# A change to a kernel

A Trainium2 kernel in Tile. Each change is traced through the code before it is run; then its result is given, and at the end why.

## The inputs

From the reference program:

~~~python
D_MODEL = 1024
BATCH = 1
SEQ = 512
DEPTH = 1
D_MIX = D_MODEL
DIFF_WIDTH = D_MIX // 2
DIFF_HEADS = 4
DIFF_QK_DIM = 64
DIFF_V_DIM = DIFF_WIDTH // DIFF_HEADS
NSA_WIDTH = D_MIX - DIFF_WIDTH
NSA_HEADS = 8
NSA_HEAD_DIM = NSA_WIDTH // NSA_HEADS
NSA_KV_HEADS = 2
NSA_GROUP = NSA_HEADS // NSA_KV_HEADS
CMP_BLOCK = 32
CMP_STRIDE = 16
CMP_HIDDEN = 256
SEL_BLOCK = 64
SEL_TOPK = 8
N_LOCAL_BLOCKS = 2
FORCE_BONUS = 1000.0
WINDOW = 512
Q_BLOCK = 128
SEL_Q_BLOCK = 32
RMS_EPS = 1e-6
NEG_BIG = -1e30
COL_DIFF_Q = DIFF_HEADS * 2 * DIFF_QK_DIM
COL_DIFF_K = DIFF_HEADS * 2 * DIFF_QK_DIM
COL_DIFF_V = DIFF_WIDTH
COL_DIFF_Z = DIFF_WIDTH
COL_NSA_Q = NSA_WIDTH
COL_NSA_KV = 6 * NSA_KV_HEADS * NSA_HEAD_DIM
COL_NSA_Z = NSA_WIDTH
COL_NSA_GATE = 3 * NSA_HEADS
IN_COLS = COL_DIFF_Q + COL_DIFF_K + COL_DIFF_V + COL_DIFF_Z + COL_NSA_Q + COL_NSA_KV + COL_NSA_Z + COL_NSA_GATE
D_CONV = 512
CONV_K = 3
N_HEADS = 8
HEAD_DIM = 64
D_ATTN = N_HEADS * HEAD_DIM
N_IDX_HEADS = 8
def setup_inputs(seed=0):
    out = dict(first_inputs(seed))
    for name, value in second_inputs(seed + 1).items():
        if name != "x":
            out[name + "_2"] = value
    return out
def setup_inputs(seed=0):
    import zlib
    import numpy as np
    out = dict(_drawn_inputs(seed))
    spreads = {}
    factors = {'norm_g': 2.673,
     'diff_q_norm_g': 4.71,
     'diff_k_norm_g': 5.756,
     'diff_lambda_q1': 34.09,
     'diff_lambda_k2': 3.112,
     'diff_subln_g': 4.824,
     'nsa_q_norm_g': 8.0,
     'nsa_k_norm_g': 8.0,
     'cmp_pos': 3.667,
     'cmp_b1': 8.0,
     'g_mix_2': 2.696,
     'b_gate_2': 8.0,
     'g_ffn_2': 11.792,
     'g_final_2': 7.745,
     'rel_bias_2': 3.434}
    for name, (base, spread) in spreads.items():
        noise = np.random.default_rng([zlib.crc32(name.encode()), seed]).standard_normal(out[name].shape)
        drawn = base * np.exp(spread * noise) if base else spread * noise
        out[name] = __import__('jax').numpy.asarray(drawn.astype(out[name].dtype))
    for name, factor in factors.items():
        out[name] = (out[name] * factor).astype(out[name].dtype)
    return out
~~~

## The kernel

This version passes the check below. Parts that the changes do not touch are left out, as marked.

~~~python
import contextlib
import heapq
import math
import concourse.bass as bass
import concourse.tile as tile
from concourse import mybir
from concourse.masks import make_identity
F32 = mybir.dt.float32
F32R = mybir.dt.float32r
AF = mybir.ActivationFunctionType
OP = mybir.AluOpType
AX = mybir.AxisListType.X
P = 128
# ... lines 14 to 21 left out
LAG = {"hid": 6000, "qr": 7500, "kr": 4000, "q": 6000, "k": 11000, "nk": 9500, "i": 6500, "h": 8000, "pc": 7500, "od": 4000, "or": 3000}
FILL = {"b": 900, "c0": 1200, "c1": 2800, "d0": 2000, "d1": 2000, "d2": 500, "d3": 100, "i": 1100, "n0": 1000, "n1": 600, "n2": 1000, "n3": 5100, "t": 1900}
WAHEAD, LOADS, DNS = 3, 6, 4000.0
# ... lines 25 to 35 left out
BUFS = {"k8": 13, "k4": 16, "k2": 19, "kh": 4, "sm": 28}
def span(i):
    return (i + 1) * P
class Kernel:
# ... lines 40 to 51 left out
        self.after = None
# ... lines 53 to 63 left out
    def t(self, cls, shape, dt=F32, name="w"):
        return self.pool.tile(shape, dt, name=name, tag=cls, bufs=BUFS[cls])
# ... lines 66 to 80 left out
    def defer(self, ns, fn, tag=None):
        heapq.heappush(self.pending, (self.clock + ns, self.serial, tag, fn))
        self.serial += 1
    def flush(self, tag=None):
        was, self.busy = self.busy, True
        while True:
            due = [e for e in self.pending if tag is None or e[2] == tag]
            if not due:
                break
            e = min(due, key=lambda e: e[:2])
            self.pending.remove(e)
            heapq.heapify(self.pending)
            e[3]()
        self.busy = was
# ... lines 95 to 118 left out
        while self.tails if fn is None else fn in self.tails:
# ... lines 120 to 128 left out
    def ensure(self, *tags):
        for tag in tags:
            while tag not in self.done:
                assert self.step() or tag in self.done, tag
            self.drain(tag) if DRAIN else self.flush(tag)
# ... lines 134 to 153 left out
    def unit(self, srcs, nk, n, cls="k4", ns=5160.0):
        self.units.append((srcs, nk, n, cls, ns))
    def _load(self):
        srcs, nk, n, cls, _ = self.units[self.loaded]
        raw = self.t(cls, [P, nk, n], F32, "raw")
        for c0, ap in srcs:
            self.nc.sync.dma_start(raw[:, :, c0:c0 + ap.shape[-1]], ap)
        self.raws[self.loaded] = raw
        self.loaded += 1
    def _split(self):
        _, nk, n, cls, _ = self.units[self.split]
        raw = self.raws.pop(self.split)
        hi = self.t(cls, [P, nk, n], F32R, "whi")
        lo = self.t(cls, [P, nk, n], F32R, "wlo")
        self.nc.scalar.copy(hi, raw)
        every = POOL[self.phase]
        (self.nc.gpsimd if every and self.split % every == 0 else self.nc.vector).tensor_tensor(
            lo, raw, hi.bitcast(F32), op=OP.subtract)
# ... lines 172 to 189 left out
def krows(w, k0, nk, c0, n):
    return w[k0 * P:(k0 + nk) * P, c0:c0 + n].rearrange("(k p) n -> p k n", p=P)
# ... lines 192 to 203 left out
def build(tc, pool, psum, dram, h):
    nc = tc.nc
    K = Kernel(tc, pool, psum, dram, h)
    t, ps, defer, tick = K.t, K.ps, K.defer, K.tick
    V, A, G = nc.vector, nc.scalar, nc.gpsimd
# ... lines 209 to 212 left out
    wg, wu, wd = h["w_ffn_gate_2"][0], h["w_ffn_up_2"][0], h["w_ffn_down_2"][0]
# ... lines 214 to 220 left out
    def copy(eng, o, i):
        if eng is A:
            A.copy(o, i)
        else:
            eng.tensor_copy(o, i)
# ... lines 226 to 231 left out
    def gen_ii(tag, lhs, w, cols, n, parts, evac, packed=True, wr=None, beside=(), cls="k4", ns=5160.0):
        for k0, nk in parts:
            srcs, c = [], 0
            for c0, m in cols:
                srcs.append((c, krows(w, (wr or 0) + k0, nk, c0, m)))
                c += m
            K.unit(srcs, nk, n, cls, ns)
            for piece in beside:
                piece.load()
        per = 2 if packed else 1
        def gen():
            banks = None
            for pi, (k0, nk) in enumerate(parts):
# ... lines 245 to 248 left out
                for tt in range(NT):
                    a, bank = tt % per, banks[tt // per]
                    for k in range(nk):
                        K.mm3(bank[:, a, :], lhs(k0 + k, tt), (wh[:, k, :], wl[:, k, :]),
# ... lines 253 to 261 left out
    def gen_i(tag, rhs, w, tiles, evac, nk=8, base=0):
        per = 8 // nk
        groups = [tiles[a:a + per] for a in range(0, len(tiles), per)]
        for grp in groups:
            c0 = base + grp[0] * P
            K.unit([(0, krows(w, 0, nk, c0, P * len(grp)))], nk, P * len(grp))
# ... lines 268 to 282 left out
    def gen_tt(tag, lhs, w, nk, evac, per=1, cls="k4"):
        blocks = parts_of(nk, per)
        for k0, n in blocks:
            K.unit([(0, krows(w[0], w[1] + k0, n, 0, D))], n, D, cls)
        def gen():
            held = [K.take() for _ in blocks]
            for tt in range(NT):
                banks = [ps([P, T], name="acc") for _ in range(2)]
                for c in range(2):
                    s = slice(c * T, (c + 1) * T)
                    for (k0, n), (wh, wl) in zip(blocks, held):
                        for k in range(n):
                            K.mm3(banks[c], lhs(k0 + k, tt), (wh[:, k, s], wl[:, k, s]),
                                  k0 + k == 0, k0 + k == nk - 1)
# ... lines 297 to 329 left out
    def lhs_of(name):
        def f(k, tt):
            a = S[name]
            if K.pending:
                K.flush((name, tt))
# ... lines 335 to 337 left out
    def rhs_of(name):
        def f(k):
            a = S[name]
            for tt in range(NT if K.pending else 0):
                K.flush((name, tt))
            return a[0][k // 4][:, k % 4, :], a[1][k // 4][:, k % 4, :]
        return f
    xin = [t("k4", [P, D], F32, "xt") for _ in range(NT)]
    gB1 = t("k4", [P, D], F32, "gB")
# ... lines 347 to 379 left out
    def constants():
# ... lines 381 to 393 left out
        for c, nm in enumerate(("q1", "k1", "q2", "k2")):
            nc.sync.dma_start(lmb[:, c, :], bcast(h["diff_lambda_" + nm][0], 64))
# ... lines 396 to 404 left out
        V.tensor_scalar(maskc, dist, 0.0, NEG, op0=OP.is_gt, op1=OP.mult)
# ... lines 406 to 408 left out
        V.tensor_scalar(cmask, cmask, 0.0, NEG, op0=OP.is_gt, op1=OP.mult)
        V.tensor_scalar(rowok, rowok, 31.0, None, op0=OP.is_ge)
# ... lines 411 to 422 left out
    def relative_rows():
        nc.sync.dma_start(rbT, h["rel_bias_2"].rearrange("b h -> h b"))
        rel = t("k4", [P, 640], F32, "rel")[0:8]
# ... lines 426 to 446 left out
    def cls(n):
        return "k4" if n > 4 else "k2"
    def pair_split(src, n):
        q = t(cls(n), [P, n, 2, 64], F32R, "qs")
        A.copy(q[:, :, 0, :], src)
        V.tensor_sub(q[:, :, 1, :], src, f32(q[:, :, 0, :]))
# ... lines 453 to 460 left out
    def heads_T(src, n, t0, put, wait, tag):
        def go():
            for a in range(n):
                for eng, dst, srcs in put(a):
# ... lines 465 to 467 left out
                    copy(eng, dst[:, :, (t0 + a) * P:(t0 + a + 1) * P], f32(pt))
            tick()
        defer(wait, go, tag)
    def q_evac(dst, qrow, extra=None):
        def evac(t0, n, bank):
# ... lines 473 to 478 left out
            def go():
# ... lines 480 to 483 left out
                heads_T(qs, n, t0, lambda a: [(A, S[dst], [qs[:, 4 * a + c] for c in range(4)])], LAG["q"], dst)
            defer(LAG["qr"], go, dst)
        return evac
    def dk_evac(u):
        def evac(t0, n, bank):
            view = bank.rearrange("p a (c d) -> p (a c) d", d=64)
            r = head_rms(view, 8)
            R = t("k2", [P, 8, 64], F32, "R")
            G.tensor_tensor(R, GD[:, None, :].to_broadcast([P, 8, 64]), r[:, :, None].to_broadcast([P, 8, 64]),
                            op=OP.mult)
            def go():
# ... lines 495 to 497 left out
                heads_T(None, n, t0, lambda a: [(A, S["dKd%d" % u], [kh[:, 4 * a + c] for c in range(4)]),
                                                (V, S["dKl%d" % u], [kl[:, 4 * a + c] for c in range(4)])],
                        LAG["k"], "dk%d" % u)
            defer(LAG["kr"], go, "dk%d" % u)
# ... lines 502 to 511 left out
        V.tensor_scalar(ex, ex, 1.0, None, op0=OP.add)
        V.reciprocal(gates[:, tt, :], ex)
    def softmax_rows(sc, bias, scale, n, z):
        p = t("k2", [P, T], F32, "p")
        nm = sm(1)
        V.tensor_tensor_reduce(out=p[:, :n], in0=sc[:, :n], in1=bias, scale=-scale, scalar=3e38,
                               op0=OP.add, op1=OP.min, accum_out=nm)
        S["exp"] = A.activation(p[:, :n], p[:, :n], AF.Exp, scale=-1.0, bias=nm, accum_out=z).ins
        return p
    def new_PT():
        return ([t("k4", [P, 2, T], F32R, "PTa") for _ in range(2)],
                [t("k2", [P, 2, 256], F32R, "PTb") for _ in range(2)])
    def probs_T(p, i, PT):
# ... lines 525 to 531 left out
        for src, (dh, dl) in pieces:
            A.copy(dh, src)
            V.tensor_sub(dl, src, f32(dh))
# ... lines 535 to 569 left out
    held, spread_heads = [], [0]
    def diff_head(hd, fill):
# ... lines 572 to 574 left out
        def finish():
            if "dv%d" % u not in K.done:
                return defer(1000, finish, "diff")
# ... lines 578 to 584 left out
            def sums():
# ... lines 586 to 592 left out
                def spread():
                    if "dz" not in K.done:
                        return defer(1000, spread, "diff")
# ... lines 596 to 606 left out
                defer(LAG["or"], spread, "diff")
                tick()
            defer(LAG["od"], sums, "diff")
        for i in range(NT):
# ... lines 611 to 625 left out
            def go(i=i, p=pp[0], tail=tail):
# ... lines 627 to 631 left out
                if i == NT - 1:
                    defer(LAG2, finish, "diff")
            defer(LAG1 + 1000, go, "diff")
# ... lines 635 to 639 left out
    for u in range(2):
        for nm in ("dQ%d", "dKd%d", "dKl%d", "nQ%d", "nK%d"):
            MAKE[nm % u] = lambda: t("k8", [P, 4, T], F32R, "qk")
        MAKE["dV%d" % u] = lambda: t("k8", [P, 2, 4, 256], F32R, "dV")
    for nm in ("dz", "nz"):
        MAKE[nm] = lambda: t("k8", [P, 4, T], F32, "z")
# ... lines 646 to 649 left out
    def nv_make():
        return t("k4", [P, 2, 4, P], F32R, "nV")
    def nkv_evac(g):
        MAKE["nV%d" % g] = nv_make
        def evac(t0, n, bank):
            kv = bank.rearrange("p a (b v d) -> p (a b) v d", v=2, d=64)
            r = head_rms(kv[:, :, 0, :], 4)
            R = t("k2", [P, 2, 2, 64], F32, "R")
# ... lines 658 to 664 left out
            def go():
# ... lines 666 to 668 left out
                heads_T(None, n, t0, lambda a: [(A, S["nK%d" % g], [kh[:, 2 * a], kh[:, 2 * a + 1],
                                                                   kl[:, 2 * a], kl[:, 2 * a + 1]])],
                        LAG["nk"], "nkv%d" % g)
            defer(LAG["kr"], go, "nkv%d" % g)
        return evac
    KC = K.const([P, 64], "KC")
    def cmp_evac(m, o):
# ... lines 676 to 682 left out
        def go():
            Af = t("k4", [P, 16, 2, 32], F32, "Af")
# ... lines 685 to 696 left out
        defer(6000, go, "cmp")
    class Compress:
        def __init__(self, v):
            self.v, self.loaded, self.k0 = v, 0, 0
        def load(self):
            if self.loaded < 16:
                K.unit([(0, krows(cw1[self.v], self.loaded, 4, 0, 256))], 4, 256, ns=860.0)
                self.loaded += 4
        def step(self):
            k0, v = self.k0, self.v
            if k0 >= 16:
                return
            if k0 == 0:
                K.flush("cmp")
# ... lines 711 to 713 left out
            for k in range(4):
                a = At[:, k0 + k].rearrange("p l c -> p (l c)")
                K.mm(self.bank, a, wh[:, k, :], k0 + k == 0, False)
                K.mm(self.bank, a, wl[:, k, :], False, k0 + k == 15)
            self.k0 += 4
            if self.k0 == 16:
                H = t("k2", [P, 256], F32, "H")
                A.copy(H, self.bank)
                def go():
# ... lines 723 to 733 left out
                    if v:
                        defer(LAG["hid"], cmp_finish, "hid")
                defer(LAG["hid"], go, "hid")
            tick()
    def cmp_finish():
        for v in range(2):
# ... lines 740 to 744 left out
            if v == 0:
# ... lines 746 to 761 left out
                defer(2500, go, "kc")
            else:
# ... lines 764 to 770 left out
                def split():
                    VB = t("k4", [P, 8, P], F32R, "VB")
# ... lines 773 to 775 left out
                defer(5000, split, "vb")
            tick()
    def cmp_attention(g):
        st = {}
        def rows(tt):
# ... lines 781 to 785 left out
            nm, z = sm(4), sm(4)
            for c in range(4):
                V.tensor_tensor_reduce(out=s[:, c, :], in0=sc[:, c, :], in1=cmask[:, tt, :],
                                       scale=-2.0 ** -(4 * g + c + 1), scalar=3e38, op0=OP.add, op1=OP.min,
                                       accum_out=nm[:, c:c + 1])
            for c in range(4):
                A.activation(s[:, c, :], s[:, c, :], AF.Exp, scale=-1.0, bias=nm[:, c:c + 1],
# ... lines 793 to 812 left out
            defer(LAG["pc"], go, "pc%d" % g)
            tick()
        return rows
    def nsa_pair(j, fill, beside=None):
        g = j // 2
        st = {}
        def finish(item):
# ... lines 820 to 825 left out
            def close():
                second = "og" in st
                if "rows%d" % g not in K.done or second and "nz" not in K.done:
                    return defer(1000, close, "nsa")
                K.flush("pc%d" % g)
                K.flush("vb")
# ... lines 832 to 844 left out
        for item in range(4):
# ... lines 846 to 850 left out
            for i in range(NT):
# ... lines 852 to 861 left out
                def go(i=i, p=p, item=item, tail=tail):
# ... lines 863 to 867 left out
                    if i == NT - 1:
                        defer(LAG2, lambda item=item: finish(item), "nsa")
                defer(LAG1, go, "nsa")
# ... lines 871 to 878 left out
    def X_load(src):
        a = [t("k8", [P, NT, T], F32, "X") for _ in range(2)]
        for c in range(2):
            nc.sync.dma_start(a[c], src[:, c * T:(c + 1) * T].rearrange("(a p) n -> p a n", p=P))
# ... lines 883 to 908 left out
    def gain(name):
        g = t("k4", [P, D], F32, "gB")
        nc.sync.dma_start(g, bcast(h[name][0] if name != "g_final_2" else h[name], D))
        return g
    for nm in ("g_mix_2", "g_ffn_2", "g_final_2"):
        MAKE[nm] = lambda nm=nm: gain(nm)
    def next_norm(gname, tag, store=None):
        def evac(tt, banks):
# ... lines 917 to 920 left out
            defer(LAG["h"], lambda: put_hT(xn, tt, S[tag]), (tag, tt))
# ... lines 922 to 939 left out
    for nm in ORDER.split():
        nm, _, b = nm.partition(":")
        makers[nm](**({"beside": [cmp[int(v)] for v in b]} if b else {}))
    ends = {"d": ("diff", "oTd", 0), "n": ("nsa", "oTn", 4)}
    final = SEQ[-2]
    early = "d" if final == "n" else "n"
    K.after, nm, k0 = ends[early]
    for c0 in range(0, D, 256):
        gen_ii("%s%d" % (nm, c0), pair_lhs(nm), w_out, [(c0, 256)], 256, [(0, 4)], add_X(c0), wr=k0)
    K.after, nm, k0 = ends[final]
    gen_tt("wo", pair_lhs(nm), (w_out, k0), 4, next_norm("g_mix_2", "h2", X_store))
# ... lines 951 to 953 left out
    for u in range(2):
        for nm in ("iQ%d", "bQ%d"):
            MAKE[nm % u] = lambda: t("k8", [P, 4, T], F32R, "qk")
    for nm in ("iK", "bK"):
        MAKE[nm] = lambda: t("k4", [P, 2, T], F32R, "bK")
# ... lines 959 to 961 left out
    def i_evac(u):
        def evac(tt, n, bank):
            qs = pair_split(bank[:, 0, 0:256].rearrange("p (c d) -> p c d", d=64), 4)
            heads_T(None, 1, tt, lambda a: [(A, S["iQ%d" % u], [qs[:, c] for c in range(4)])], LAG["i"], "idx")
            if u == 0:
                kh, kl = dup_split(bank[:, :, 256:320], 1)
                heads_T(None, 1, tt, lambda a: [(V, S["iK"], [kh[:, 0], kl[:, 0]])], LAG["i"], "idx")
# ... lines 969 to 971 left out
    def bq_evac(u):
        def evac(tt, n, bank):
            src = bank[:, 0, 0:256].rearrange("p (c d) -> p c d", d=64)
            qs = t("k2", [P, 4, 2, 64], F32R, "qs")
            A.activation(qs[:, :, 0, :], src, AF.Copy, scale=0.125)
            V.scalar_tensor_tensor(qs[:, :, 1, :], src, 0.125, f32(qs[:, :, 0, :]), op0=OP.mult, op1=OP.subtract)
            heads_T(None, 1, tt, lambda a: [(A, S["bQ%d" % u], [qs[:, c] for c in range(4)])], LAG["i"], "bq")
            if u == 0:
                kh, kl = dup_split(bank[:, :, 256:320], 1)
                heads_T(None, 1, tt, lambda a: [(V, S["bK"], [kh[:, 0], kl[:, 0]])], LAG["i"], "bq")
            else:
                v = S["bV"]
                A.copy(v[:, tt, 0:64], bank[:, 0, 256:320])
                V.tensor_sub(v[:, tt, 64:P], bank[:, 0, 256:320], f32(v[:, tt, 0:64]))
        return evac
    MAKE["yc"] = lambda: [t("k8", [P, 4, T], F32R, "yc") for _ in range(2)]
    for c in range(4):
        MAKE["sg%d" % c] = lambda: t("k8", [P, 4, T], F32, "sg")
    def conv_evac(m, o):
        kind, c = m // 4, m % 4
        if kind == 1:
            S["cc"] = t("k2", [P, T], F32, "cc")
            A.copy(S["cc"], o)
        elif kind == 2:
            u = t("k2", [P, T], F32, "cu")
            V.tensor_tensor(u, o, S["cc"], op=OP.mult)
            y = t("k2", [P, T], F32, "cy")
            w = [vec[:, 16 + 4 * k + c:17 + 4 * k + c] for k in range(3)]
            A.activation(y, u, AF.Copy, scale=w[2])
            V.scalar_tensor_tensor(y[:, 1:], u[:, :T - 1], w[1], y[:, 1:], op0=OP.mult, op1=OP.add)
            V.scalar_tensor_tensor(y[:, 2:], u[:, :T - 2], w[0], y[:, 2:], op0=OP.mult, op1=OP.add)
            S["cy"] = y
        else:
            y = S["cy"]
            V.tensor_tensor(y, o, y, op=OP.mult)
            yh, yl = [a[:, c, :] for a in S["yc"]]
            A.copy(yh, y)
            V.tensor_sub(yl, y, f32(yh))
    def gate_evac(m, o):
        sg = S["sg%d" % (m // 4)][:, m % 4, :]
        if m < 8:
            S["sig"] = A.activation(sg, o, AF.Sigmoid, bias=vec[:, m:m + 1]).ins
        else:
            A.copy(sg, o)
    def ya_evac(m, o):
        sg = S["sg%d" % (m // 4)][:, m % 4, :]
        V.tensor_tensor(sg, o, sg, op=OP.mult)
    MAKE["m"] = lambda: [[t("k8", [P, 4, T], F32R, "mg") for _ in range(2)] for _ in range(2)]
    def yb_evac(m, o):
        mg = t("k2", [P, T], F32, "mg1")
        V.tensor_tensor(mg, o, S["sg%d" % (2 + m // 4)][:, m % 4, :], op=OP.mult)
        G.tensor_tensor(mg, mg, S["sg%d" % (m // 4)][:, m % 4, :], op=OP.add)
        mh, ml = [a[m // 4][:, m % 4, :] for a in S["m"]]
        A.copy(mh, mg)
        V.tensor_sub(ml, mg, f32(mh))
    def rhs4(name):
        def f(k):
            return S[name][0][:, k, :], S[name][1][:, k, :]
        return f
    K.after = None
    gen_ii("idx0", h2l, w_in2, [(2176, 256), (2688, 64)], 320, thirds, i_evac(0), packed=False)
    gen_ii("idx1", h2l, w_in2, [(2432, 256), (2752, 8)], 264, thirds, i_evac(1), packed=False)
    gen_ii("bq0", h2l, w_in2, [(1536, 256), (2048, 64)], 320, thirds, bq_evac(0), packed=False)
    gen_ii("bq1", h2l, w_in2, [(1792, 256), (2112, 64)], 320, thirds, bq_evac(1), packed=False)
    gen_i("conv", h2r, w_in2, [4, 8, 0, 5, 9, 1, 6, 10, 2, 7, 11, 3], conv_evac)
    gen_i("ga", h2r, w_in2, list(range(8)), gate_evac, base=2760)
    gen_i("ya", rhs4("yc"), wa, list(range(8)), ya_evac, nk=4)
    gen_i("gb", h2r, w_in2, list(range(8, 16)), gate_evac, base=2760)
    K.after = "dsa"
    MAKE["at"] = lambda: [t("k8", [P, 4, T], F32R, "at") for _ in range(2)]
    gen_i("yb", rhs4("at"), wb, list(range(8)), yb_evac, nk=4)
    for c0 in range(0, D, 256):
        gen_ii("wo2%d" % c0, lhs_of("m"), w_out2, [(c0, 256)], 256, [(0, 4)], add_X(c0))
    m_lhs = lhs_of("m")
    gen_tt("wo2", lambda k, tt: m_lhs(k + 4, tt), (w_out2, 4), 4, lambda tt, banks: rows_evac(tt, banks))
    K.after = None
    doubles = list(range(11))
    chunks = [(0, 2)] + [(f, 4) for f in range(2, 22, 4)]
    def final_evac(tt, banks):
        halves = add_rows(tt, banks)
        o = rms_rows(halves, S["g_final_2"], True)
        for c in range(2):
            nc.sync.dma_start(out[tt * P:(tt + 1) * P, c * T:(c + 1) * T], o[c])
    def act_make():
        return [t("k8", [P, 4, T], F32R, "act") for _ in range(2)]
    for f0, nf in chunks:
        MAKE["act%d" % f0] = act_make
        lhs = pair_lhs("act%d" % f0)
        K.after = "full%d" % f0
        if f0 + nf < 22:
            for c0 in range(0, D, 256):
                gen_ii("dn%d_%d" % (f0, c0), lhs, wd, [(c0, 256)], 256, parts_of(nf, 2), add_X(c0), wr=f0,
# ... lines 1064 to 1070 stand in the diff
        else:
            hi, lo = t("k4", [P, 4, 256], F32R, name + "h"), t("k4", [P, 4, 256], F32R, name + "l")
        A.copy(hi, src)
        eng.tensor_tensor(lo, src, f32(hi), op=OP.subtract)
        return hi, lo
    class Pair:
# ... lines 1077 to 1088 stand in the diff
            R = self.raw
            while self.prepared <= upto and self.prepared < 7:
                n = steps[self.prepared]
                if n == "1":
                    src = R["11"]
                elif n == "2":
                    src = R["21"]
                elif n == "6":
                    self.t1, self.t2 = [t("k4", [P, 4, 256], F32, "sum") for _ in range(2)]
                    V.tensor_tensor(self.t1, R["12"], R["11"], op=OP.subtract)
                    V.tensor_tensor(self.t2, R["22"], self.t1, op=OP.subtract)
                    src = self.t2
                elif n == "5":
                    src = self.t1
                elif n == "7":
                    V.tensor_tensor(R["12"], R["12"], R["22"], op=OP.subtract)
                    src = R["12"]
                elif n == "4":
                    V.tensor_tensor(R["21"], R["21"], self.t2, op=OP.subtract)
# ... lines 1108 to 1114 stand in the diff
            a = S["hA" + {"1": "11", "2": "12", "3": "S4", "4": "22", "5": "S1", "6": "S2", "7": "S3"}[n]]
            for f in range(2):
                for k in range(4):
                    s = slice(f * P, (f + 1) * P)
                    K.mm3(bank[:, f, :], (wh[:, k, s], wl[:, k, s]), (a[:, 0, k, :], a[:, 1, k, :]),
                          first and f == 0 and k == 0, True)
            tick()
        def keep(self, bank):
            s = t("k2", [P, 2, 256], F32, "part")
            A.copy(s, bank)
            return s
        def add(self, bank, part):
            s = t("k2", [P, 2, 256], F32, "gu")
            V.tensor_tensor(s, bank, part, op=OP.add)
            return s
        def close(self, c, gate, up):
            f0 = next(a for a, n in chunks if a <= 2 * self.d < a + n)
            act, r = S["act%d" % f0], 2 * self.d - f0
            sg = gate if c == 0 else t("k2", [P, 2, 256], F32, "sl")
            A.activation(sg, gate, AF.Silu)
            V.tensor_tensor(sg, up, sg, op=OP.mult)
            hi, lo = [a[:, r:r + 2, c * 256:(c + 1) * 256] for a in act]
            A.copy(hi, sg)
            V.tensor_sub(lo, sg, f32(hi))
        def step(self, n):
            b = self.b
            if n in "125":
                b[n] = ps([P, 2, 256], name="acc")
                self.product(n, b[n], True)
            if n == "1":
                self.p1 = self.keep(b["1"])
            elif n == "2":
                self.gate0 = self.add(b["2"], self.p1)
            elif n == "6":
                self.product(n, b["1"], False)
                self.u2 = self.keep(b["1"])
            elif n == "7":
                self.product(n, b["1"], False)
                u3 = self.keep(b["1"])
                self.up1 = self.add(b["5"], u3)
            elif n == "4":
                self.product(n, b["1"], False)
                self.close(1, b["1"], self.up1)
            elif n == "3":
                self.product(n, b["5"], False)
                self.close(0, self.gate0, self.add(b["5"], self.u2))
# ... lines 1161 to 1166 stand in the diff
            blocks = [("11", xn[0]), ("12", xn[1])]
        else:
            x0 = rows3[c]
            s = [t("k2", [P, T], F32, "xs") for _ in range(4)]
            V.tensor_tensor(s[0], xn[0], xn[1], op=OP.add)
            V.tensor_tensor(s[1], s[0], x0[0], op=OP.subtract)
            V.tensor_tensor(s[2], xn[0], x0[0], op=OP.subtract)
            V.tensor_tensor(s[3], x0[1], s[1], op=OP.subtract)
            blocks = [("S2", s[1]), ("S1", s[0]), ("S3", s[2]), ("22", xn[1]), ("S4", s[3])]
        for nm, src in blocks:
            pt = ps([P, 4, P], name="pt")
            for k in range(4):
                K.tr(pt[:, k, :], src[:, k * P:(k + 1) * P], identF)
            hi, lo = [S["hA" + nm][:, a, :, c * P:(c + 1) * P] for a in range(2)]
            A.copy(hi, pt)
            V.tensor_sub(lo, pt, f32(hi))
# ... lines 1183 to 1191 stand in the diff
            plan += [(d, n) for n in "2657"] + ([(d + 1, "1")] if d + 1 < 11 else []) + [(d, "4"), (d, "3")]
        need = [(d, "1265743".index(n)) for d, n in plan]
# ... lines 1194 to 1207 stand in the diff
                    K.flush(("h3", tt))
            pairs[d].step(n)
            if n == "3":
                K.done.update("full%d" % f0 for f0, nf in chunks if f0 + nf == 2 * d + 2 and d < 10)
            while went < int(due[j] + 1e-6) and K.step():
                went += 1
        K.done.add("full18")
    K.prefetch(1)
    x_load(2)
    K.prefetch(2)
    x_load(3)
    K.prefetch(3)
    for tt in range(NT):
        halves = [xin[tt][:, 0:T], xin[tt][:, T:D]]
        xn = rms_rows(halves, gB1, BOTH)
        if tt == 0:
            K._split()
        put_hT(xn, tt, S["hT"])
        if tt:
            K.step()
    constants()
    K.ensure("dQ0", "dk0")
    def compressed(g):
        if g == 0:
            K.ensure(*[b.split(":")[0] for b in ORDER.split() if ":" in b])
            K.drain("hid")
            K.drain("kc")
        rows = cmp_attention(g)
        for tt in range(NT):
            rows(tt)
            K.fill(FILL["c%d" % g])
        K.done.add("rows%d" % g)
    needs = {"d0": ("dQ0", "dk0"), "d2": ("dQ1", "dk1"), "n0": ("nQ0", "nkv0"), "n2": ("nQ1", "nkv1")}
    jobs = SEQ.split()
    left = [job for job in jobs if job[0] == early]
    for job in jobs:
        kind, c = job[0], int(job[1])
        K.ensure(*needs.get(job, ()))
        K.phase = kind
        if kind == "d":
            diff_head(c, FILL[job])
        else:
            nsa_pair(c, FILL[job], None if c % 2 else lambda: compressed(c // 2))
        if kind == early:
            left.remove(job)
        elif left == []:
            left = None
            K.ensure(early + "z")
            if early == "d":
                K.ensure("dv1")
            K.flush(ends[early][0])
            K.done.add(ends[early][0])
    K.drain()
    K.done.add(ends[final][0])
    K.ensure("wo")
    def index_scores(i, fill):
        n = span(i)
        acc = t("k2", [P, T], F32, "acc")
        for hd in range(8):
            sc = scores(S["iQ%d" % (hd // 4)][:, hd % 4, i * P:(i + 1) * P], S["iK"][:, 0], S["iK"][:, 1], n)
            r = t("k2", [P, T], F32, "r")
            A.activation(r[:, :n], sc, AF.Relu)
            V.scalar_tensor_tensor(acc[:, :n], r[:, :n], iws[:, i, hd:hd + 1],
                                   maskc[:, T - n:] if hd == 0 else acc[:, :n], op0=OP.mult, op1=OP.add)
            tick()
            K.fill(fill)
        return acc
    def top_mask(i, acc, fill):
        n = span(i)
        for _ in range(16):
            m8 = sm(8)
            V.max(m8, acc[:, :n])
            V.match_replace(acc[:, :n], m8, acc[:, :n], TAKEN)
            K.fill(fill)
        V.tensor_scalar(S["M"][:, i - 1, :n], acc[:, :n], TAKEN, NEG, op0=OP.not_equal, op1=OP.mult)
    MAKE["M"] = lambda: t("k8", [P, 3, T], F32, "M")
    dsa_steps = [(hd, i) for hd in range(8) for i in range(NT)]
    bias = {}
    def dsa_bias(k):
        if k >= len(dsa_steps):
# ... lines 1288 to 1297 left out
    def dsa_head(hd, fill):
# ... lines 1299 to 1308 left out
                V.tensor_sub(S["at"][1][:, hd // 2, :], S["ob"], f32(S["at"][0][:, hd // 2, :]))
        for i in range(NT):
# ... lines 1311 to 1322 left out
            def go(i=i, p=p, tail=tail):
# ... lines 1324 to 1328 left out
                if i == NT - 1:
                    defer(LAG2, finish)
            defer(LAG1, go)
            tick()
            K.fill(fill)
    K.phase = "i"
# ... lines 1335 to 1339 left out
    K.phase = "t"
# ... lines 1341 to 1343 left out
    K.phase = "b"
# ... lines 1345 to 1355 left out
    K.phase = "f"
# ... lines 1357 to 1366 left out
    with tc.tile_pool(name="sb", bufs=1) as pool, \
# ... lines 1368 to 1386 left out
~~~

## The check

Each version is built for the chip and then run in the instruction-level simulator with its race detector on. The run must end, and the outputs must be finite and agree with the reference within bounds. A version can fail by a data race, a semaphore race, a deadlock, NaN or inf, wrong values, a read of memory that it has not written, or a refusal by the build. The simulator fills memory that was never written with NaN and refuses most reads of bytes that still belong to an earlier tile. Tile gives a tile its slot at its first write; tiles of one tag take their slots in the order in which the code first writes them, while other ready work may be reordered; a deadlock over slots is found when the kernel is built.

## Change 1, to the kernel above

~~~diff
--- before.py
+++ after.py
@@ -1064,7 +1064,7 @@
                        cls="k2", ns=DNS)
         else:
             gen_tt("dn", lhs, (wd, f0), nf, final_evac)
-    def split_of(src, eng, name, early):
+    def split_of(src, eng, name, early=False):
         if early:
             both = t("k8", [P, 2, 4, 256], F32R, name + "h")
             hi, lo = both[:, 0], both[:, 1]
@@ -1077,12 +1077,17 @@
         def __init__(self, d):
             self.d, self.w, self.b, self.raw = d, {}, {}, None
             self.prepared = 0
+        def fetch(self, nm):
+            r = t("k4", [P, 4, 256], F32, "raw")
+            nc.sync.dma_start(r, krows(wg if nm[1] == "1" else wu, 4 * (nm[0] == "2"), 4, self.d * 256, 256))
+            return r
         def load(self):
             if self.raw is None:
-                self.raw = {}
-                for nm, w, k0 in (("11", wg, 0), ("21", wg, 4), ("12", wu, 0), ("22", wu, 4)):
-                    r = self.raw[nm] = t("k4", [P, 4, 256], F32, "raw")
-                    nc.sync.dma_start(r, krows(w, k0, 4, self.d * 256, 256))
+                self.raw = {nm: self.fetch(nm) for nm in ("11", "21", "12", "22")}
+        def begin(self):
+            for n, nm in (("1", "11"), ("2", "21")):
+                self.w[n] = split_of(self.fetch(nm), V, "w", self.d == 0)
+            self.prepared = 2
         def prepare(self, upto):
             steps = ("1", "2", "6", "5", "7", "4", "3")
             self.load()
@@ -1108,7 +1113,7 @@
                     src = R["21"]
                 else:
                     src = R["22"]
-                self.w[n] = split_of(src, V, "w", self.d == 0 and n in "12")
+                self.w[n] = split_of(src, V, "w")
                 self.prepared += 1
         def product(self, n, bank, first):
             wh, wl = self.w.pop(n)
@@ -1161,6 +1166,7 @@
     for nm in ("11", "12", "22", "S1", "S2", "S3", "S4"):
         MAKE["hA" + nm] = lambda: t("k8", [P, 2, 4, 256], F32R, "hA")
     rows3 = {}
+    pairs = [Pair(d) for d in doubles]
     def put_hA(tt):
         xn, c = rows3[tt], tt % 2
         if tt < 2:
@@ -1183,9 +1189,10 @@
             tick()
     def rows_evac(tt, banks):
         rows3[tt] = rms_rows(add_rows(tt, banks), S["g_ffn_2"])
-        defer(LAG["h"], lambda: put_hA(tt), ("h3", tt))
+        defer(LAG["h"] if tt < 2 else 1e9, lambda: put_hA(tt), ("h3", tt))
+        if tt < 2:
+            pairs[tt].begin()
     def feed_forward():
-        pairs = [Pair(d) for d in doubles]
         plan = [(0, "1"), (0, "2"), (1, "1"), (1, "2"), (0, "6"), (0, "5"), (0, "7"), (1, "6"), (0, "4"), (0, "3"),
                 (1, "5"), (1, "7"), (2, "1"), (1, "4"), (1, "3")]
         for d in doubles[2:]:
@@ -1194,14 +1201,15 @@
         start, lead = plan.index((0, "3")) + 1, plan.index((2, "3")) + 1
         due = [0.0] * start + [16.0 * (j + 1 - start) / (lead - start) for j in range(start, lead)]
         due += [16.0 + 16.0 * (j + 1 - lead) / 7 for j in range(lead, len(plan))]
-        pairs[0].load()
         for tt in range(2):
             K.flush(("h3", tt))
         went = 0
         for j, (d, n) in enumerate(plan):
+            if j in (2, 4):
+                K.flush(("h3", 1 + j // 2))
             for a in range(j, min(j + WAHEAD, len(plan))):
                 pairs[need[a][0]].prepare(need[a][1])
-            for a in range(j, min(j + LOADS, len(plan))):
+            for a in range(j, min(j + LOADS, len(plan))) if j > 1 else ():
                 pairs[plan[a][0]].load()
             if n not in "12":
                 for tt in range(2, NT):
~~~

### Trace

1. Hunks in order.
   - `split_of` gets the default `early=False`.
   - `Pair.fetch(nm)` writes one "k4" tile `[P,4,256]` by DMA. `load` now calls it four times.
   - `Pair.begin` fetches "11" and "21" separately, splits them into `self.w["1"]` and `self.w["2"]`, and sets `prepared = 2`. Tags: k4, plus k8 for d=0.
   - `prepare` drops its early argument.
   - `pairs` moves from `feed_forward` up to `build`.
   - `rows_evac` defers `put_hA` by 1e9 for tt 2 and 3, and calls `pairs[tt].begin()` for tt 0 and 1.
   - `feed_forward` loses `pairs[0].load()`, flushes ("h3",2) at j=2 and ("h3",3) at j=4, and skips the LOADS loop while j≤1.

2. Does `fetch` read the same DRAM as before? The old table was 11: wg,0; 21: wg,4; 12: wu,0; 22: wu,4. In the new form `nm[1] == "1"` selects wg for 11 and 21 and wu otherwise. `4 * (nm[0] == "2")` gives 0, 4, 0, 4 for 11, 21, 12, 22. All four agree, with the same column `self.d * 256`.

3. Do names exist before use? `pairs = [Pair(d) for d in doubles]` stands after `class Pair` and `doubles`. `rows_evac` runs only when the "wo2" generator is stepped, after `build` has defined everything. `prepare` starts from `prepared == 2` for pairs 0 and 1, so its next item is steps[2] = "6". That item reads `R["12"]` and `R["11"]`, and `self.load()` at the head of `prepare` fills them. The second fetch of "11" and "21" writes fresh tiles, and `split_of` writes hi and lo into tiles of their own, so `R["21"]` can be overwritten at "4" without touching the split copies.

4. Is `raw` ever unloaded because of `if j > 1 else ()`? At j=0, a runs 0..2, with pairs 0, 0, 1. `prepare` calls `load` before the while test, so both pairs load there. Pair 2 stands at plan index 12 and is reached by LOADS=6 from j=7. The skipped loops at j=0 and j=1 would cover indices 0..6 and so only pairs 0 and 1. Nothing is missed.

5. Do products read hA blocks before they are written? j=0 is (0,"1"), which reads hA11; j=1 is (0,"2"), which reads hA12. j=2 and j=3 do the same for pair 1. In `put_hA`, tt<2 writes exactly "11" and "12", with c = 0 and 1 covering the 256 columns, and both are flushed before the plan starts. At j=4, (0,"6") reads hAS2, which needs tt=2 and tt=3. The flush at j=2 runs tt=2 (c=0), and the one at j=4 runs tt=3 (c=1) before `step`. The loop under `n not in "12"` then finds nothing. The x0 operands `rows3[0]` and `rows3[1]` are kept in the dictionary.

6. Could 1e9 strand the closures or trap another call? `flush(tag)` picks entries by tag without looking at the time, so ("h3",2) is found. A clock-driven run, or a full flush in left-out lines, would merely execute `put_hA` earlier, when its inputs already exist. `K.pending` being nonempty only makes `lhs_of` and `rhs_of` flush by their own tags.

7. Slots of k4 (16) during "wo2". `gen_tt` with nk=4 and per=1 holds four hi/lo pairs, 8 tiles, to the last tt. `g_ffn_2` takes one: 9. At tt=0, `begin` writes raw "11" and raw "21", whose splits go to k8, so at most 11. At tt=1: raw, hi, lo (12), the first raw falls free (11), then raw, hi, lo gives 14, settling at 13. The following units "dn0_*" are of cls "k2", so prefetching them adds no k4 tile. The bodies of `add_rows` and `rms_rows` are left out. Two slots remain for temporaries, and these would end before `begin`.

8. Slots of k4 in `feed_forward`. At j=0, loads of pairs 0 and 1 give 8, and the four splits of pair 1 make 12. The wo2 weights have only earlier readers in code, so waiting for them closes no cycle. At j=2, `prepare` for (0,"6") writes t1 (13), R11 falls free (12), then t2 (13) and hi, lo (15). At j=3 pair 1's "1" has been popped: 13, plus hi and lo of "5" is 15, then t1 is free. At j=4, after the other pop: 12 plus 2 = 14. The old schedule reached the same 12 at j=1 and the same 15 at j=2, because pair 0's first splits lay in k8 there too.

9. Slots of k8 (13) during wo2: X 2, the upper `m` pair 2, hA11 and hA12 2, early splits 2, making 8. The `sg`, `yc` and `at` tiles have their last readers earlier. At j=4: X 2 and hA 7, with act0's 2 following once `close` runs; the early tiles were last read at j=0 and j=1. At most 13 even if those counted.

10. Slots of k2 (19). `rows3` keeps four pairs of halves, 8, if its left-out allocation is k2. At j=2: gate0 1 and four "xs" give 13, plus prefetched dn tiles. Previously both delayed closures could run at j=4 with two gates live, 14. So the new peak in this region is no higher. At the wo2 end, `rows3[2]` and `rows3[3]` both stay, which the 8000 ns lag could already allow.

11. PSUM: flushing at j=2 allocates five "pt" tiles one after another while only pair 0's `b["1"]` and `b["5"]` or `b["2"]` exist; `b["5"]` is not made before j=5. Each pt is evacuated by the `A.copy` and `V.tensor_sub` that follow it. At j=4 the held banks are two "1" banks. The left-out pool depth already served that case.

12. Operands: `split_of` uses `A.copy` and a VectorE subtract from SBUF to SBUF at partition 0, both legal. The DMA is the old form on sync. Tile draws the DMA-to-copy and copy-to-matmul waits from these tiles. The Trainium skill ("DMA: Bandwidth & Descriptors") makes the full completion count the proof of landing, and a tracked tile gets that wait.

13. Weighing: no wrong index, no unwritten read and no slot cycle followed from the printed lines. The riskiest new access is `begin` at tt=1, taking k4 to 14 of 16 while the eight wo2 weights still await tt 2 and 3. The `cls="k2"` of the next units closes it. The remaining doubt is the left-out temporaries of `rms_rows` and the prefetch depth. The forecast is that the version passes.

Verdict before the run: it passes the check (chance of passing: 80 in 100).

### Result

The version passed the check.

## Why change 1 passed

A near version deadlocked:

~~~text
DeadlockException: Deadlock detected!
Tile gB_8403 (needed by I-8404, InstDMACopy from kernel.py::911) is waiting for a slot of tag 'k4' of pool 'sb' (bufs=16); all of that tag's slots are held by raw_8379, raw_8381, raw_8383, raw_8385, raw_8393, raw_8395, raw_8397, raw_8399, whi_8271, whi_8329, whi_8335, whi_8341, wlo_8272, wlo_8330, wlo_8336, wlo_8342.
If the tiles on a line above must be live at the same time, raise bufs= for their tag or give some of them another tag.
  line 1386, in kernel: with tile.TileContext(nc, schedule_with_timeline_sim=True) as tc:
~~~

From that version to this one (the hunks that bear on the fault; 3 others are left out):

~~~diff
--- before.py
+++ after.py
@@ -1078,10 +1078,15 @@
             self.d, self.w, self.b, self.raw = d, {}, {}, None
             self.prepared = 0
+        def fetch(self, nm):
+            r = t("k4", [P, 4, 256], F32, "raw")
+            nc.sync.dma_start(r, krows(wg if nm[1] == "1" else wu, 4 * (nm[0] == "2"), 4, self.d * 256, 256))
+            return r
         def load(self):
             if self.raw is None:
-                self.raw = {}
-                for nm, w, k0 in (("11", wg, 0), ("21", wg, 4), ("12", wu, 0), ("22", wu, 4)):
-                    r = self.raw[nm] = t("k4", [P, 4, 256], F32, "raw")
-                    nc.sync.dma_start(r, krows(w, k0, 4, self.d * 256, 256))
+                self.raw = {nm: self.fetch(nm) for nm in ("11", "21", "12", "22")}
+        def begin(self):
+            for n, nm in (("1", "11"), ("2", "21")):
+                self.w[n] = split_of(self.fetch(nm), V, "w", self.d == 0)
+            self.prepared = 2
         def prepare(self, upto):
             steps = ("1", "2", "6", "5", "7", "4", "3")
@@ -1184,9 +1189,8 @@
             tick()
     def rows_evac(tt, banks):
-        if tt == 0:
-            pairs[0].prepare(1)
-            pairs[1].load()
         rows3[tt] = rms_rows(add_rows(tt, banks), S["g_ffn_2"])
-        defer(LAG["h"], lambda: put_hA(tt), ("h3", tt))
+        defer(LAG["h"] if tt < 2 else 1e9, lambda: put_hA(tt), ("h3", tt))
+        if tt < 2:
+            pairs[tt].begin()
     def feed_forward():
         plan = [(0, "1"), (0, "2"), (1, "1"), (1, "2"), (0, "6"), (0, "5"), (0, "7"), (1, "6"), (0, "4"), (0, "3"),
~~~

The tight place is tag `k4`, 16 slots, while "wo2" runs. `held = [K.take() for _ in blocks]` keeps four `whi` and four `wlo` up to the last `tt`. The near version's message lists exactly these eight, plus eight `raw`, with `gB_8403` waiting. There `rows_evac` at `tt == 0` called `pairs[0].prepare(1)` and `pairs[1].load()` before `rms_rows(..., S["g_ffn_2"])`. All eight raws have readers in `feed_forward`, such as steps "6" and "4", so none falls free. The weights wait for later `tt`; likely the last trip's matmuls stand, in the first-write order of the PSUM tag, behind the `pt` tiles of `put_hA(0)`, whose transposes need `gB`.

The passing version evaluates `S["g_ffn_2"]` first: 8 + 1 = 9. Only then does `pairs[tt].begin()` run, and each `fetch` there makes a raw whose only readers are the two instructions of `split_of`. Pair 0 splits into "k8". Pair 1 adds four split tiles, so the count settles at 13. Even with both raws of a call unreleased the sum is 15. The four long-lived raws per pair come only in `feed_forward`, when no later trip needs the weights or `gB`.

The deciding rule comes from the message and the check's text: a tile takes its slot at first write, in code order within a tag, and a full tag must be freed by work that can still run.

On a chip. No chip run of this version is shown, and a pass in the simulator leaves that open.

The trace in hindsight. The forecast was right. Step 7 decided it: 9, at most 11 at tt=0, then 12, 11, 14, 13 at tt=1 all recount.

Step 13 is incomplete in "The `cls="k2"` of the next units closes it": that keeps prefetched weights out of `k4`, but the near version had the same `cls="k2"` and deadlocked. It also takes `gB` before the fetches and raws read only by their split.

Step 11 is loose in "`b["5"]` or `b["2"]` exist" at j=2: (0,"5") is plan index 5, so only `b["1"]` and `b["2"]` have been made, as its own next clause implies.

The pass settles the doubts about `rms_rows` temporaries and prefetch for this build. Steps 7, 9, 10 and 11 rested partly on left-out allocations.

To carry over. When loads are moved ahead into a phase that still holds its own weights in the same tag, count the slots in first-write order, lazily made tiles such as `gB` included, and check that whenever the tag is full, some holder's last reader can run before the next tile that needs a slot.
